# A change to a kernel

A Trainium2 kernel in Tile. Each change is traced through the code before it is run; then its result is given, and at the end why.

## The reference

~~~python
import jax, jax.numpy as jnp
from jax import lax
import numpy as np
D_MODEL = 1024
BATCH = 1
SEQ = 512
DEPTH = 1
CHUNK = 64
Q_BLOCK = 128
N_META = 16
SB_HEADS = 8
SB_HEAD_DIM = 64
GLA_HEADS = 4
GLA_HEAD_DK = 128
GLA_HEAD_DV = 256
GATE_RANK = 16
GATE_TAU = 16.0
D_FF = 2816
CONV_W = 3
N_BRANCHES = 2
EPS = 1e-6
SB_WIDTH = SB_HEADS * SB_HEAD_DIM
GLA_K_WIDTH = GLA_HEADS * GLA_HEAD_DK
GLA_V_WIDTH = GLA_HEADS * GLA_HEAD_DV
IN_WIDTHS = (SB_WIDTH, SB_WIDTH, SB_WIDTH, GLA_K_WIDTH, GLA_K_WIDTH, GLA_V_WIDTH, GLA_V_WIDTH, GATE_RANK, N_BRANCHES * D_MODEL)
IN_TOTAL = 3 * SB_WIDTH + 2 * GLA_K_WIDTH + 2 * GLA_V_WIDTH + GATE_RANK + N_BRANCHES * D_MODEL
kernel_name = "hybrid_stickbreak_gla_convffn_block"
def _rmsnorm(x, g):
    xf = x.astype(jnp.float32)
    y = xf * lax.rsqrt(jnp.mean(xf * xf, axis=-1, keepdims=True) + EPS)
    return (y * g.astype(jnp.float32)).astype(x.dtype)
def _split_cols(a, widths):
    outs, start = [], 0
    for w in widths:
        outs.append(a[..., start:start + w])
        start += w
    return outs
def _heads(a, n_heads):
    b, l, _ = a.shape
    return a.reshape(b, l, n_heads, -1).transpose(0, 2, 1, 3)
def _stick_breaking(q, k, v):
    b, h, lp, dh = q.shape
    nb = lp // Q_BLOCK
    scale = dh ** -0.5
    kpos = jnp.arange(lp)
    qb = q.reshape(b, h, nb, Q_BLOCK, dh).transpose(2, 0, 1, 3, 4)
    def block(args):
        qi, i = args
        z = jnp.einsum('bhqd,bhkd->bhqk', qi, k).astype(jnp.float32) * scale
        qpos = i * Q_BLOCK + jnp.arange(Q_BLOCK)
        strict = kpos[None, :] < qpos[:, None]
        u = jnp.where(strict, jax.nn.log_sigmoid(-z), 0.0)
        tail = lax.cumsum(u, axis=3, reverse=True) - u
        w = jnp.where(strict, jnp.exp(jax.nn.log_sigmoid(z) + tail), 0.0)
        return jnp.einsum('bhqk,bhkd->bhqd', w.astype(v.dtype), v)
    out = lax.map(block, (qb, jnp.arange(nb)))
    return out.transpose(1, 2, 0, 3, 4).reshape(b, h, lp, dh)
def _gla(q, k, v, g):
    b, h, lp, dk = q.shape
    dv = v.shape[-1]
    nc = lp // CHUNK
    def to_chunks(a):
        return a.reshape(b, h, nc, CHUNK, a.shape[-1]).transpose(2, 0, 1, 3, 4)
    qc, kc, vc, gc = to_chunks(q), to_chunks(k), to_chunks(v), to_chunks(g)
    causal = jnp.tril(jnp.ones((CHUNK, CHUNK), dtype=bool))
    def step(state, inp):
        qi, ki, vi, gi = inp
        cum = jnp.cumsum(gi, axis=2)
        diff = cum[:, :, :, None, :] - cum[:, :, None, :, :]
        decay = jnp.exp(jnp.where(causal[None, None, :, :, None], diff, -jnp.inf))
        att = jnp.einsum('bhtd,bhsd,bhtsd->bhts', qi, ki, decay)
        o = jnp.einsum('bhts,bhsv->bhtv', att, vi) + jnp.einsum('bhtd,bhdv->bhtv', qi * jnp.exp(cum), state)
        last = cum[:, :, -1:, :]
        state = jnp.exp(last[:, :, 0, :])[..., None] * state + jnp.einsum('bhsd,bhsv->bhdv', ki * jnp.exp(last - cum), vi)
        return state, o
    state0 = jnp.zeros((b, h, dk, dv), jnp.float32)
    _, oc = lax.scan(step, state0, (qc, kc, vc, gc))
    return oc.transpose(1, 2, 0, 3, 4).reshape(b, h, lp, dv)
def _causal_dwconv(a, w, bias):
    a_p = jnp.pad(a, ((0, 0), (CONV_W - 1, 0), (0, 0)))
    y = lax.conv_general_dilated(a_p, w[:, None, :].astype(a.dtype), window_strides=(1,), padding='VALID',
                                 dimension_numbers=('NWC', 'WIO', 'NWC'), feature_group_count=a.shape[-1])
    return y + bias.astype(a.dtype)
def setup_inputs(seed: int = 0) -> dict:
    key = jax.random.key(seed)
    ks = jax.random.split(key, 20)
    f32 = jnp.float32
    def nrm(k, shape, scale):
        return jax.random.normal(k, shape, f32) * scale
    def gain(k, n):
        return 1.0 + 0.02 * jax.random.normal(k, (DEPTH, n), f32)
    return {
        "x": nrm(ks[0], (BATCH, SEQ, D_MODEL), 1.0),
        "meta_tokens": nrm(ks[1], (N_META, D_MODEL), 1.0),
        "norm_mix_pre": gain(ks[2], D_MODEL),
        "w_in": nrm(ks[3], (DEPTH, D_MODEL, IN_TOTAL), D_MODEL ** -0.5),
        "w_gk_up": nrm(ks[4], (DEPTH, GATE_RANK, GLA_K_WIDTH), GATE_RANK ** -0.5),
        "b_gk": nrm(ks[5], (DEPTH, GLA_K_WIDTH), 0.1),
        "gla_head_norm": gain(ks[6], GLA_HEAD_DV),
        "w_sb_out": nrm(ks[7], (DEPTH, SB_WIDTH, D_MODEL), SB_WIDTH ** -0.5),
        "w_gla_out": nrm(ks[8], (DEPTH, GLA_V_WIDTH, D_MODEL), GLA_V_WIDTH ** -0.5),
        "w_o": nrm(ks[9], (DEPTH, D_MODEL, D_MODEL), D_MODEL ** -0.5),
        "norm_mix_post": gain(ks[10], D_MODEL),
        "norm_ffn_pre": gain(ks[11], D_MODEL),
        "w_ffn_up": nrm(ks[12], (DEPTH, D_MODEL, D_FF), D_MODEL ** -0.5),
        "w_ffn_gate": nrm(ks[13], (DEPTH, D_MODEL, D_FF), D_MODEL ** -0.5),
        "conv_w": nrm(ks[14], (DEPTH, CONV_W, D_FF), CONV_W ** -0.5),
        "conv_b": nrm(ks[15], (DEPTH, D_FF), 0.02),
        "w_ffn_down": nrm(ks[16], (DEPTH, D_FF, D_MODEL), D_FF ** -0.5),
        "norm_ffn_post": gain(ks[17], D_MODEL),
    }
def reference(x, meta_tokens, norm_mix_pre, w_in, w_gk_up, b_gk, gla_head_norm, w_sb_out, w_gla_out, w_o,
              norm_mix_post, norm_ffn_pre, w_ffn_up, w_ffn_gate, conv_w, conv_b, w_ffn_down, norm_ffn_post):
    b, s, _ = x.shape
    L = s + N_META
    Lp = -(-L // Q_BLOCK) * Q_BLOCK
    meta = jnp.broadcast_to(meta_tokens[None].astype(x.dtype), (b, N_META, D_MODEL))
    h = jnp.concatenate([meta, x], axis=1)
    for l in range(DEPTH):
        hn = _rmsnorm(h, norm_mix_pre[l])
        hn_p = jnp.pad(hn, ((0, 0), (0, Lp - L), (0, 0)))
        proj = hn_p @ w_in[l]
        sb_q, sb_k, sb_v, g_q, g_k, g_v, g_r, g_lr, merge = _split_cols(proj, IN_WIDTHS)
        sb = _stick_breaking(_heads(sb_q, SB_HEADS), _heads(sb_k, SB_HEADS), _heads(sb_v, SB_HEADS))
        sb = sb.transpose(0, 2, 1, 3).reshape(b, Lp, SB_WIDTH)[:, :L]
        glog = jax.nn.log_sigmoid((g_lr @ w_gk_up[l] + b_gk[l]).astype(jnp.float32)) / GATE_TAU
        gq = _heads(g_q, GLA_HEADS).astype(jnp.float32) * (GLA_HEAD_DK ** -0.5)
        gk = _heads(g_k, GLA_HEADS).astype(jnp.float32)
        gv = _heads(g_v, GLA_HEADS).astype(jnp.float32)
        o = _gla(gq, gk, gv, _heads(glog, GLA_HEADS))
        o = _rmsnorm(o, gla_head_norm[l])
        o = o.transpose(0, 2, 1, 3).reshape(b, Lp, GLA_V_WIDTH)[:, :L].astype(h.dtype)
        o = o * jax.nn.silu(g_r[:, :L])
        gates = jax.nn.sigmoid(merge[:, :L])
        gate_sb, gate_gla = gates[..., :D_MODEL], gates[..., D_MODEL:]
        mix = (gate_sb * (sb @ w_sb_out[l]) + gate_gla * (o @ w_gla_out[l])) @ w_o[l]
        h = h + _rmsnorm(mix, norm_mix_post[l])
        hn = _rmsnorm(h, norm_ffn_pre[l])
        up = hn @ w_ffn_up[l]
        act = jax.nn.gelu(_causal_dwconv(up, conv_w[l], conv_b[l]), approximate=True)
        ffn = (act * (hn @ w_ffn_gate[l])) @ w_ffn_down[l]
        h = h + _rmsnorm(ffn, norm_ffn_post[l])
    return h[:, N_META:]
_drawn_inputs = setup_inputs
def setup_inputs(seed=0):
    import zlib
    import numpy as np
    out = dict(_drawn_inputs(seed))
    spreads = {}
    factors = {'gla_head_norm': 4.892,
     'norm_mix_post': 3.547,
     'norm_ffn_pre': 3.407,
     'conv_b': 4.79,
     'norm_ffn_post': 4.973}
    for name, (base, spread) in spreads.items():
        noise = np.random.default_rng([zlib.crc32(name.encode()), seed]).standard_normal(out[name].shape)
        drawn = base * np.exp(spread * noise) if base else spread * noise
        out[name] = __import__('jax').numpy.asarray(drawn.astype(out[name].dtype))
    for name, factor in factors.items():
        out[name] = (out[name] * factor).astype(out[name].dtype)
    return out
~~~

## The kernel

This version passes the check below. Parts that the changes do not touch are left out, as marked.

~~~python
import math
from contextlib import ExitStack
import concourse.bass as bass
import concourse.tile as tile
from concourse import mybir
from concourse.masks import make_identity
from concourse._compat import with_exitstack
F32 = mybir.dt.float32
F32R = mybir.dt.float32r
I32 = mybir.dt.int32
AF = mybir.ActivationFunctionType
ALU = mybir.AluOpType
PSUM = bass.MemoryType.PSUM
P = 128
D = 1024
KT = D // P
NM = 16
SEQ = 512
T = NM + SEQ
# ... lines 20 to 25 stand in the diff
FF = 2816
FT = FF // P
EPS = 1e-6
SET_LN_EXP = 6
C_SBQ, C_SBK, C_SBV = 0, 512, 1024
C_GQ, C_GK, C_GV, C_GR, C_LR = 1536, 2048, 2560, 3584, 4608
C_MSB, C_MGLA = 4624, 5648
CHUNKS = [(0, 128), (128, 128), (256, 128), (384, 128), (512, 16)]
LEVELS = (64, 32, 16, 8, 4, 2, 1)
@with_exitstack
def block_kernel(ctx: ExitStack, tc: tile.TileContext, x, meta_tokens, norm_mix_pre, w_in, w_gk_up, b_gk,
                 gla_head_norm, w_sb_out, w_gla_out, w_o, norm_mix_post, norm_ffn_pre, w_ffn_up,
                 w_ffn_gate, conv_w, conv_b, w_ffn_down, norm_ffn_post, out):
    nc = tc.nc
    pe, act, dve, pool, sp = nc.tensor, nc.scalar, nc.vector, nc.gpsimd, nc.sync
    x = x[0]
    out = out[0]
    w_in, w_gk_up, w_sb_out, w_gla_out, w_o = w_in[0], w_gk_up[0], w_sb_out[0], w_gla_out[0], w_o[0]
    w_up, w_gate, w_down = w_ffn_up[0], w_ffn_gate[0], w_ffn_down[0]
    conv_w = conv_w[0]
    psm = ctx.enter_context(tc.tile_pool(name="psm", bufs=2, space=PSUM))
    pss = ctx.enter_context(tc.tile_pool(name="pss", bufs=4, space=PSUM))
    cst = ctx.enter_context(tc.tile_pool(name="cst", bufs=1))
    wp = ctx.enter_context(tc.tile_pool(name="wp", bufs=3))
    def mmt(name):
        return psm.tile([P, 1024], F32, tag="mm", name=name)
    def pst(name):
# ... lines 53 to 59 stand in the diff
        if hi_out is None:
# ... lines 61 to 94 stand in the diff
        dve.tensor_tensor(out=lo, in0=src, in1=f32(hi), op=ALU.subtract)
    def split_v(hi, lo, src):
        dve.tensor_copy(hi, src)
        dve.tensor_tensor(out=lo, in0=src, in1=f32(hi), op=ALU.subtract)
    def tables(n):
        return act.add_instruction(mybir.InstLoadActFuncSet(
            act_func_set_id=n, name=nc.get_next_instruction_name(), engine=mybir.EngineType.Activation, ins=[], outs=[]))
    def sigmoid(pl, x, m, nm, bufs=1):
        e = pl.tile(list(x.shape), F32, tag="lse", name=f"lse{nm}", bufs=bufs)
        act.activation(e, x, AF.Abs)
        if m is not None:
            dve.tensor_scalar(out=m, in0=x, scalar1=0.0, scalar2=None, op0=ALU.min)
        act.activation(e, e, AF.Exp, scale=-1.0)
        act.activation(e, e, AF.Ln, bias=1.0)
        if m is not None:
            dve.tensor_tensor(out=e, in0=m, in1=e, op=ALU.subtract)
        else:
# ... lines 112 to 117 stand in the diff
    tri = cst.tile([P, P], F32R, name="tri")
    neg1 = cst.tile([P, P], F32R, name="neg1")
    ucum = cst.tile([P, P], F32, name="ucum")
    tmpc = cst.tile([P, P], F32, name="tmpc")
    pool.memset(tmpc, -1.0)
    pool.tensor_copy(neg1, tmpc)
    pool.affine_select(out=tmpc, in_=tmpc, compare_op=ALU.is_ge, fill=0.0, base=0, pattern=[[-1, P]], channel_multiplier=1)
    pool.tensor_copy(tri, tmpc)
    pool.memset(ucum, 1.0 / 16.0)
    pool.affine_select(out=ucum, in_=ucum, compare_op=ALU.is_ge, fill=0.0, base=0, pattern=[[1, P]], channel_multiplier=-1)
    g3bc = cst.tile([P, D], F32, name="g3bc")
    ghbc = cst.tile([P, GV], F32, name="ghbc")
    cw = cst.tile([P, 4, FT], F32, name="cw")
    p1 = ExitStack()
    ph = p1.enter_context(tc.tile_pool(name="ph", bufs=1))
    hnh = ph.tile([P, KT, T], F32R, name="hnh")
# ... lines 134 to 148 stand in the diff
            junk = p0.tile([P, D], F32, tag="junk", name=f"junk{i}", bufs=1)
# ... lines 150 to 157 stand in the diff
                for k in range(4):
                    c = (4 * b + k) * P
                    pe.transpose(tv[:, k, :], xs[:rows, c : c + P], ident[:rows, :rows])
                split(hnh[:, 4 * b : 4 * b + 4, t_lo : t_lo + rows], hnl[:, 4 * b : 4 * b + 4, t_lo : t_lo + rows], tv)
    p2 = ExitStack()
    po_ = p2.enter_context(tc.tile_pool(name="po_", bufs=1, side="right"))
    oh = po_.tile([P, 8, TQ], F32R, name="oh")
    ol = po_.tile([P, 8, TQ], F32R, name="ol")
    act.dma_start(ghbc, gla_head_norm[0].partition_broadcast(P))
    with ExitStack() as pgs:
        pgc = pgs.enter_context(tc.tile_pool(name="pgc", bufs=1))
        mk = {}
        for h in LEVELS:
            m = pgc.tile([P, 264], F32, name=f"mk{h}")
            pool.memset(m, 1.0)
            v4 = m[:, :256].rearrange("p (c b i) -> p c b i", c=4, i=h)
            pool.affine_select(out=v4, in_=v4, compare_op=ALU.is_ge, fill=0.0, base=0,
                               pattern=[[0, 4], [-2 * h, 64 // h], [0, h]], channel_multiplier=1)
            pool.affine_select(out=v4, in_=v4, compare_op=ALU.is_ge, fill=0.0, base=h - 1,
                               pattern=[[0, 4], [2 * h, 64 // h], [0, h]], channel_multiplier=-1)
            if h <= 8:
                vt = m[:, 256:264].rearrange("p (b i) -> p b i", i=h)
                pool.affine_select(out=vt, in_=vt, compare_op=ALU.is_ge, fill=0.0, base=-112,
                                   pattern=[[-2 * h, 8 // h], [0, h]], channel_multiplier=1)
                pool.affine_select(out=vt, in_=vt, compare_op=ALU.is_ge, fill=0.0, base=112 + h - 1,
                                   pattern=[[2 * h, 8 // h], [0, h]], channel_multiplier=-1)
            mk[h] = m
        mkd = pgc.tile([P, T], F32, name="mkd")
        pool.memset(mkd, 1.0)
        vd = mkd[:, :512].rearrange("p (c t) -> p c t", c=4)
        pool.affine_select(out=vd, in_=vd, compare_op=ALU.is_equal, fill=0.0, base=0, pattern=[[0, 4], [-1, P]], channel_multiplier=1)
        pool.affine_select(out=mkd[:, 512:], in_=mkd[:, 512:], compare_op=ALU.is_equal, fill=0.0, base=-112,
                           pattern=[[-1, 16]], channel_multiplier=1)
        G = pgc.tile([P, 5, 512], F32, name="G")
        with tc.tile_pool(name="plr", bufs=2) as plr:
            wst = plr.tile([P, KT, 48], F32R, name="wst", bufs=1)
            pool.memset(f32(wst), 0.0)
            rlr = plr.tile([P, KT, RANK], F32, name="rlr", bufs=1)
            act.dma_start(rlr, cols(w_in, C_LR, RANK))
            act.copy(wst[:, :, 0:RANK], rlr)
            dve.tensor_tensor(out=wst[:, :, 32 : 32 + RANK], in0=rlr, in1=f32(wst[:, :, 0:RANK]), op=ALU.subtract)
            wg = plr.tile([P, 512], F32R, name="wg", bufs=1)
            pool.memset(f32(wg), 0.0)
            rwg = plr.tile([RANK, 512], F32, name="rwg", bufs=1)
            act.dma_start(rwg, w_gk_up)
            for q in (0, 32, 96):
                dve.tensor_copy(wg[q : q + RANK, :], rwg)
            dve.tensor_tensor(out=wg[64 : 64 + RANK, :], in0=rwg, in1=f32(wg[0:RANK, :]), op=ALU.subtract)
            bbc = plr.tile([P, 512], F32, name="bbc", bufs=1)
            act.dma_start(bbc, b_gk[0].partition_broadcast(P))
            pt = mmt("pt_lr")
            segs = [(pt[:48, 512 - SPLIT : 512], 0, SPLIT), (pt[:48, 512 : 512 + T - SPLIT], SPLIT, T)]
            for k in range(KT):
                for b, xx in enumerate((hnh, hnl)):
                    for dst, lo, hi in segs:
                        pe.matmul(dst, wst[:, k, :], xx[:, k, lo:hi], start=k == 0 and b == 0, stop=k == KT - 1 and b == 1)
            lr = pt[:, 512 - SPLIT : 512 + T - SPLIT]
            gst = plr.tile([P, T], F32R, name="gst", bufs=1)
            pool.memset(f32(gst), 0.0)
            act.copy(gst[0:RANK], lr[0:RANK])
            act.copy(gst[64 : 64 + RANK], lr[0:RANK])
            act.copy(gst[96 : 96 + RANK], lr[32 : 32 + RANK])
            dve.tensor_tensor(out=gst[32 : 32 + RANK], in0=lr[0:RANK], in1=f32(gst[0:RANK]), op=ALU.subtract)
            for c, (t, n) in enumerate(CHUNKS):
                pc = pst(f"pg{c}")
                pe.matmul(pc[:n], gst[:, t : t + n], wg, start=True, stop=True)
                X = plr.tile([P, 512], F32, tag="X", name=f"X{c}")
                dve.tensor_tensor(out=X[:n], in0=pc[:n], in1=bbc[:n], op=ALU.add)
                e = plr.tile([P, 512], F32, tag="e", name=f"e{c}")
                act.activation(e[:n], X[:n], AF.Abs)
                act.activation(e[:n], e[:n], AF.Exp, scale=-1.0)
                act.activation(e[:n], e[:n], AF.Ln, bias=1.0)
                dve.scalar_tensor_tensor(out=G[:n, c, :], in0=X[:n], scalar=0.0, in1=e[:n], op0=ALU.min, op1=ALU.subtract)
# ... lines 231 to 243 stand in the diff
        sr = pg.tile([P, 8, TQ], F32, name="sr")
        def gla(h, k, q, vT):
            pt = mmt(f"cum{h}")
            for c, (t, n) in enumerate(CHUNKS):
                pe.matmul(pt[:, t : t + n], G[:n, c, h * P : (h + 1) * P], ucum[:n, :n], start=True, stop=True)
            cum = pg.tile([P, T], F32, tag="cum", name=f"cum{h}", bufs=1)
            act.copy(cum, pt[:, :T])
            attT = pg.tile([P, T], F32, tag="attT", name=f"attT{h}", bufs=1)
            pool.memset(attT, 0.0)
            for lv in LEVELS:
                n = 512 if lv >= 16 else T
                nb = n // (2 * lv)
                cv = cum[:, :n].rearrange("p (b l) -> p b l", l=2 * lv)
                Dt = pg.tile([P, T], F32, tag="D", name=f"D{h}_{lv}", bufs=2)
                dv = Dt[:, :n].rearrange("p (b l) -> p b l", l=2 * lv)
                dve.tensor_tensor(out=dv, in0=cv, in1=cv[:, :, lv - 1 : lv].broadcast_to([P, nb, 2 * lv]), op=ALU.subtract)
                act.activation(dv[:, :, lv:], dv[:, :, lv:], AF.Exp)
                act.activation(dv[:, :, :lv], dv[:, :, :lv], AF.Exp, scale=-1.0)
                kt = pg.tile([P, T], F32, tag="kt", name=f"kt{h}_{lv}", bufs=2)
                pool.memset(kt, 0.0)
                qt = pg.tile([P, 264], F32, tag="qt", name=f"qt{h}_{lv}", bufs=2)
# ... lines 265 to 268 left out
                dve.tensor_tensor(out=ktv[:, :, :lv], in0=kv[:, :, :lv], in1=dv[:, :, :lv], op=ALU.mult)
                dve.tensor_tensor(out=qtv, in0=qv[:, :, lv:], in1=dv[:, :, lv:], op=ALU.mult)
                pl = pst(f"pl{h}_{lv}")
                for c in range(4):
                    pe.matmul(pl[:, c * 64 : c * 64 + 64], kt[:, c * P : (c + 1) * P], qt[:, c * 64 : c * 64 + 64], start=True, stop=True)
                if n == T:
                    pe.matmul(pl[:, 256:264], kt[:, 400:528], qt[:, 256:264], start=True, stop=True)
# ... lines 276 to 296 left out
            eq = pg.tile([P, T], F32, tag="D", name=f"eq{h}", bufs=2)
# ... lines 298 to 305 left out
            kd = pg.tile([P, T], F32, tag="D", name=f"kd{h}", bufs=2)
# ... lines 307 to 317 left out
            ss = pg.tile([P, 5], F32, tag="ss", name=f"gss{h}", bufs=2)
            dve.memset(ss, 1.0)
            junk = pg.tile([P, GV], F32, tag="gj", name=f"gj{h}", bufs=1)
            S = None
            for c, (t, n) in enumerate(CHUNKS):
                po = pst(f"po{h}_{c}")
                ops = [(ah[:, t : t + n], vh[:, c, :]), (ah[:, t : t + n], vl[:, c, :]), (al[:, t : t + n], vh[:, c, :])]
                if c:
                    a, b = qh[:, t - P : t - P + n], ql[:, t - P : t - P + n]
                    ops += [(a, Sh), (a, Sl), (b, Sh)]
                for i, (a, b) in enumerate(ops):
                    pe.matmul(po[:n, :GV], a, b, start=i == 0, stop=i == len(ops) - 1)
                act.activation(junk[:n], po[:n, :GV], AF.Square, accum_out=ss[:n, c : c + 1])
                dve.tensor_copy(ob[:n, c, :], po[:n, :GV])
                if c < 4:
                    pu = pst(f"pu{h}_{c}")
                    a, b = kh[:, c * P : (c + 1) * P], kl[:, c * P : (c + 1) * P]
                    for i, (aa, bb) in enumerate(((a, vh), (a, vl), (b, vh))):
                        pe.matmul(pu[:, :GV], aa, bb[:, c, :], start=i == 0, stop=i == 2)
                    Sn = pg.tile([P, GV], F32, tag="S", name=f"S{h}_{c}", bufs=2)
                    if c == 0:
                        dve.tensor_copy(Sn, pu[:, :GV])
                    else:
                        dve.scalar_tensor_tensor(out=Sn, in0=S, scalar=el[:, c : c + 1], in1=pu[:, :GV], op0=ALU.mult, op1=ALU.add)
                    S = Sn
                    Sh = pg.tile([P, GV], F32R, tag="Sh", name=f"Sh{h}_{c}", bufs=2)
                    Sl = pg.tile([P, GV], F32R, tag="Sl", name=f"Sl{h}_{c}", bufs=2)
# ... lines 345 to 351 stand in the diff
            for c0, ncs in ((0, 2), (2, 2), (4, 1)):
                tp = pst(f"ot{h}_{c0}")
                for c in range(ncs):
                    t, n = CHUNKS[c0 + c]
                    o = ob[:n, c0 + c, :]
                    dve.scalar_tensor_tensor(out=o, in0=o, scalar=r[:n, c0 + c : c0 + c + 1], in1=ghbc[:n], op0=ALU.mult, op1=ALU.mult)
                    for u in range(2):
                        pe.transpose(tp[:, (2 * u + c) * P : (2 * u + c) * P + n], o[:, u * P : (u + 1) * P], ident[:n, :n])
                t, e = CHUNKS[c0][0], CHUNKS[c0 + ncs - 1][0] + CHUNKS[c0 + ncs - 1][1]
                lo = max(t, T0)
                d = (slice(None), slice(2 * h, 2 * h + 2), slice(lo - T0, e - T0))
                g = pg.tile([P, 2, 256], F32, tag="gated", name=f"gated{h}_{c0}", bufs=1)[:, :, : e - lo]
                dve.tensor_tensor(out=g, in0=tp.rearrange("p (u t) -> p u t", u=2)[:, :, lo - t : e - t], in1=sr[d], op=ALU.mult)
                split(oh[d], ol[d], g)
# ... lines 366 to 368 left out
            if h + 1 < GH:
                kqv = gla_proj(h + 1)
    pm = p1.enter_context(tc.tile_pool(name="pm", bufs=1))
    sbh = pm.tile([P, 4, T], F32R, name="sbh")
    sbl = pm.tile([P, 4, T], F32R, name="sbl")
    tg = pm.tile([P, 8, TQ], F32, name="tg")
# ... lines 375 to 387 stand in the diff
                o, n = slice(64 * hd, 64 * hd + 64), slice(64 - 64 * hd, 128 - 64 * hd)
                pool.memset(f32(hi[n, hd, :]), 0.0)
                pool.memset(f32(lo[n, hd, :]), 0.0)
# ... lines 391 to 397 stand in the diff
            vl = pa.tile([P, 5, P], F32R, tag="vl", name=f"svl{j}", bufs=2)
            tp = pst(f"svt{j}")
            for c in range(4):
                pe.transpose(tp[:, c * P : (c + 1) * P], vT[:, c * P : (c + 1) * P], ident)
            split(vh[:, 0:4, :], vl[:, 0:4, :], tp.rearrange("p (c v) -> p c v", c=4))
            tp = pst(f"svu{j}")
            pe.transpose(tp[:16, :P], vT[:, 512:528], ident)
            split(vh[:16, 4, :], vl[:16, 4, :], tp[:16, :P])
            return (*r, vh, vl)
        def logits(dst, k, q, hd, ks, qs, st):
            for i, (a, b) in enumerate(((k[0], q[0]), (k[0], q[1]), (k[1], q[0]))):
                pe.matmul(dst, a[:, ks], b[:, hd, qs], start=st and i == 0, stop=False, skip_group_check=True)
        def softplus(z, n, rows, nm, i):
            e = pa.tile([P, 512], F32, tag="e", name=f"e{nm}", bufs=2)
            act.activation(e[:rows, :n], z, AF.Abs)
            act.activation(e[:rows, :n], e[:rows, :n], AF.Exp, scale=-1.0)
            act.activation(e[:rows, :n], e[:rows, :n], AF.Ln, bias=1.0)
            v = pa.tile([P, 512], F32, tag="v", name=f"v{nm}", bufs=2)
            dve.scalar_tensor_tensor(out=v[:rows, :n], in0=z, scalar=0.0, in1=e[:rows, :n], op0=ALU.max, op1=ALU.add)
            return v
        def strict(ap, base, pattern):
            pool.affine_select(out=ap, in_=ap, compare_op=ALU.is_ge, fill=0.0, base=base, pattern=pattern, channel_multiplier=-1)
        def parts(src, tag, nm, rows, n, shape, bufs=1):
            hi = pa.tile(shape, F32R, tag=tag + "h", name=f"{tag}h{nm}", bufs=bufs)
            lo = pa.tile(shape, F32R, tag=tag + "l", name=f"{tag}l{nm}", bufs=bufs)
            split_v(hi[:rows, :n], lo[:rows, :n], src)
            return hi, lo
        def two(dst, lhs, hl, c1):
            for i in range(2):
                pe.matmul(dst, lhs, hl[i][c1], start=False, stop=False, skip_group_check=True)
        def weights(z, rows, n, nm, masks, tag, bufs):
# ... lines 429 to 432 left out
        def sb(j, kh, kl, qh, ql, vh, vl):
# ... lines 434 to 452 left out
            v3 = softplus(z3, 288, P, f"3{j}", 3)
# ... lines 454 to 471 left out
            for hd in range(2):
                R = S(64 * hd, 64 * hd + 64)
                act.copy(sbh[R, j, 0:16], pm16[:64, 16 * hd : 16 * hd + 16])
                dve.tensor_tensor(out=sbl[R, j, 0:16], in0=pm16[:64, 16 * hd : 16 * hd + 16], in1=f32(sbh[R, j, 0:16]), op=ALU.subtract)
            for hd in range(2):
# ... lines 477 to 479 left out
                for i in (2, 1, 0):
                    t = max(i * P, NM)
                    n = T - t
                    nm = f"{i}{j}_{hd}"
                    z = pst(f"z{nm}")[:, :n]
                    logits(z, k, q, hd, S(i * P, i * P + P), S(t, T), True)
                    vi = softplus(z, n, P, nm, i)
                    dg = i * P + P - t
                    strict(vi[:, :dg], t - i * P - 1, [[1, dg]])
                    vp = parts(vi[:, :n], f"v{i}", nm, P, n, [P, n])
                    two(z, tri, vp, (S(0, P), S(0, n)))
                    for ip, pp in done:
                        two(z[:, ip * P - t :], neg1, pp, (S(0, P), S(0, T - ip * P)))
                    two(z[:, 384 - t :], neg1, c3p, (S(0, P), S(144 * hd, 144 * hd + 144)))
                    done.append((i, vp))
                    wts.append((i, t, weights(z, P, n, nm, lambda w: strict(w[:, :dg], t - i * P - 1, [[1, dg]]), f"w{i}", 1)))
                po = pst(f"po{j}_{hd}")
                first = True
                for i, t, wt in reversed(wts):
                    for a, b in ((vh, wt[0]), (vl, wt[0]), (vh, wt[1])):
                        pe.matmul(po[:64, t - NM :], a[:, i, R], b, start=first, stop=False, skip_group_check=True)
                        first = False
                for a, b in ((vh, w3[0]), (vl, w3[0]), (vh, w3[1])):
                    pe.matmul(po[:64, 384 - NM :], a[:, 3, R], b[:, 144 * hd : 144 * hd + 144], start=False, stop=False, skip_group_check=True)
                for a, b in ((vh, ws[0]), (vl, ws[0]), (vh, ws[1])):
                    pe.matmul(po[:64, 512 - NM :], a[:16, 4, R], b[:16, 32 * hd + 16 : 32 * hd + 32], start=False, stop=True, skip_group_check=True)
# ... lines 506 to 514 stand in the diff
            sb(j, *r)
            if j < 3:
                r = sb_proj(j + 1)
            gated_gla(2 * j)
            gated_gla(2 * j + 1)
    p2.close()
    p2 = ExitStack()
    pr = p2.enter_context(tc.tile_pool(name="pr", bufs=1, side="right"))
    mh = pr.tile([P, 8, TQ], F32R, name="mh")
# ... lines 524 to 538 stand in the diff
    hb = pf.tile([P, 4, D], F32, name="hb")
    p3 = ExitStack()
    pn = p3.enter_context(tc.tile_pool(name="pn", bufs=1))
    h2h = pn.tile([P, KT, TQ], F32R, name="h2h")
    h2l = pn.tile([P, KT, TQ], F32R, name="h2l")
    act.dma_start(g3bc, norm_ffn_post[0].partition_broadcast(P))
    with tc.tile_pool(name="pw", bufs=1) as pw:
        g1bc = pw.tile([P, D], F32, name="g1bc")
        g2bc = pw.tile([P, D], F32, name="g2bc")
        act.dma_start(g1bc, norm_mix_post[0].partition_broadcast(P))
        act.dma_start(g2bc, norm_ffn_pre[0].partition_broadcast(P))
        cr = pw.tile([FT, 4, P], F32, name="cr")
        act.dma_start(cr[:, 0:3, :], conv_w.rearrange("r (m p) -> m r p", p=P))
        act.dma_start(cr[:, 3, :], conv_b[0].rearrange("(m p) -> m p", p=P))
        tp = pst("cwt")
# ... lines 554 to 571 stand in the diff
            dve.scalar_tensor_tensor(out=hh[:n], in0=pt[:n], scalar=r, in1=g1bc[:n], op0=ALU.mult, op1=ALU.mult)
            dve.tensor_tensor(out=hh[:n], in0=hh[:n], in1=xt[:n], op=ALU.add)
            hs = pw.tile([P, D], F32, tag="hs", name=f"hs{i}", bufs=2)
            ss2 = pw.tile([P, 1], F32, tag="ss2", name=f"wst{i}", bufs=2)
            act.activation(hs[:n], hh[:n], AF.Square, accum_out=ss2[:n])
            r = rstd_of(pw, ss2[:n], D, f"ffn{i}")
            dve.scalar_tensor_tensor(out=hs[:n], in0=hh[:n], scalar=r, in1=g2bc[:n], op0=ALU.mult, op1=ALU.mult)
            for b in range(2):
                tp = pst(f"ht{i}_{b}")
                tv = tp.rearrange("p (k t) -> p k t", k=4)[:, :, :n]
                for k in range(4):
                    c = (4 * b + k) * P
                    pe.transpose(tv[:, k, :], hs[:n, c : c + P], ident[:n, :n])
                split(h2h[:, 4 * b : 4 * b + 4, t : t + n], h2l[:, 4 * b : 4 * b + 4, t : t + n], tv)
    p2.close()
    pq = ctx.enter_context(tc.tile_pool(name="pq", bufs=1, side="right"))
    fh = pq.tile([P, FT, SEQ], F32R, name="fh")
# ... lines 589 to 606 stand in the diff
    with tc.issue_after(last_gelu.ins):
        tables(SET_LN_EXP)
    p3.close()
    with tc.tile_pool(name="pd", bufs=1) as pd:
        QC = 256
        wdh = pd.tile([P, FT, QC], F32R, name="wdh")
        wdl = pd.tile([P, FT, QC], F32R, name="wdl")
# ... lines 614 to 616 left out
        def down(c0, ncol, dsts):
            step = 1024 // ncol
            for k0 in range(0, FT, step):
                nk = min(step, FT - k0)
                wh, wl = load_w(w_down[k0 * P : (k0 + nk) * P, c0 : c0 + ncol].rearrange("(k p) m -> p k m", p=P), nk, f"d{c0}_{k0}")
                for kk in range(nk):
                    k = k0 + kk
                    for i in range(4):
                        t = slice(i * P, i * P + P)
                        for q, (a, b) in enumerate(((fh, wh), (fh, wl), (fl, wh))):
                            pe.matmul(dsts[i], a[:, k, t], b[:, kk, :], start=k == 0 and q == 0, stop=k == FT - 1 and q == 2)
        junk = pd.tile([P, 512], F32, name="dj")
        yb = pd.tile([P, 4, D], F32, name="yb")
        def stats(i, src, c0, q):
            n = src.shape[-1]
            act.activation(junk[:, :n], src, AF.Square, accum_out=ssq[:, i, q : q + 1])
            dve.tensor_tensor(out=yb[:, i, c0 : c0 + n], in0=src, in1=g3bc[:, c0 : c0 + n], op=ALU.mult)
# ... lines 634 to 640 left out
        for k0 in range(0, FT, 4):
            nk = min(4, FT - k0)
            load_w(w_down[k0 * P : (k0 + nk) * P, 768:].rearrange("(k p) m -> p k m", p=P), nk, f"e{k0}",
                   hi_out=wdh[:, k0 : k0 + nk, :], lo_out=wdl[:, k0 : k0 + nk, :])
        pl = [mmt("e01"), mmt("e23")]
        for i in range(4):
            dst = pl[i // 2][:, (i % 2) * 512 : (i % 2) * 512 + QC]
# ... lines 648 to 662 left out
def kernel(**inputs):
# ... lines 664 to 669 left out
    for name in _INS:
        a = _np.ascontiguousarray(inputs[name])
        arrays[f"in_{name}_dram"] = a
        args.append(nc.dram_tensor(f"in_{name}_dram", a.shape, mybir.dt.from_np(a.dtype), kind="ExternalInput").ap())
    for i, (shape, dtype) in enumerate(_OUTS):
        args.append(nc.dram_tensor(f"out_{i}_dram", shape, mybir.dt.from_np(_np.dtype(dtype)), kind="ExternalOutput").ap())
# ... lines 676 to 679 left out
~~~

## The check

Each version is built for the chip and then run in the instruction-level simulator with its race detector on. The run must end, and the outputs must be finite and agree with the reference within bounds. A version can fail by a data race, a semaphore race, a deadlock, NaN or inf, wrong values, a read of memory that it has not written, or a refusal by the build. The simulator fills memory that was never written with NaN and refuses most reads of bytes that still belong to an earlier tile. Tile gives a tile its slot at its first write; tiles of one tag take their slots in the order in which the code first writes them, while other ready work may be reordered; a deadlock over slots is found when the kernel is built. The race detector takes semaphore waits and drains, with what follows from them, as order. Queue order serves between TensorE's matmuls and transposes, except in the row-tile case below; on another engine it does not order a compute instruction's write after an earlier compute instruction's read, whatever the distance. It also counts as data races, when nothing orders them, two engines on one PSUM bank and 32-partition quadrant, reads included; two matmuls from different row tiles of one tiling mode into one bank and quadrant; and two Pool instructions in which different Q7 cores both read or both write the same 16 partitions, the cores being counted from each operand's start partition. A wait on an engine's compute instruction covers its earlier compute instructions. Most reads of SBUF or PSUM bytes last written under another tensor's name are refused, padding included.

## Change 1, to the kernel above

~~~diff
--- before.py
+++ after.py
@@ -20,6 +20,10 @@
 SPLIT = 272
 T0 = 14
 TQ = T - T0
+ALL = ((0, SPLIT), (SPLIT, T))
+LATE = ((T0, SPLIT), (SPLIT, T))
+OUTS = ((0, SPLIT - T0), (SPLIT - T0, TQ))
+FFNS = ((0, 256), (256, TQ))
 SBH, SBD = 8, 64
 GH, GK, GV = 4, 128, 256
 RANK = 16
@@ -53,7 +57,7 @@
         return pss.tile([P, 512], F32, tag="s", name=name)
     def f32(ap):
         return ap.bitcast(F32)
-    def load_w(src, nk, name, view=None, hi_out=None, lo_out=None):
+    def load_w(src, nk, name, hi_out=None, lo_out=None, lo_eng=pool):
         ncol = src.shape[-1]
         raw = wp.tile([P, nk, ncol], F32, tag="raw", name=f"raw_{name}")
         sp.dma_start(raw, src)
@@ -61,34 +65,33 @@
             hi_out = wp.tile([P, nk, ncol], F32R, tag="wh", name=f"wh_{name}", bufs=2)
             lo_out = wp.tile([P, nk, ncol], F32R, tag="wl", name=f"wl_{name}", bufs=2)
         act.copy(hi_out, raw)
-        pool.tensor_tensor(out=lo_out, in0=raw, in1=f32(hi_out), op=ALU.subtract)
+        lo_eng.tensor_tensor(out=lo_out, in0=raw, in1=f32(hi_out), op=ALU.subtract)
         return hi_out, lo_out
     def cols(w, c0, n=P):
         return w[:, c0 : c0 + n].rearrange("(k p) m -> p k m", p=P)
-    def proj(w, xh, xl, t0, name, off=0, apart=False):
+    def proj(w, xh, xl, segs, name, apart=False):
         wh, wl = w
-        nk = wh.shape[1]
-        m = wh.shape[2]
+        nk, m = wh.shape[1], wh.shape[2]
+        (l0, l1), (_, l2) = segs
         pt = mmt(f"pt_{name}")
-        segs = [(pt[:m, 512 - SPLIT + t0 : 512], t0, SPLIT), (pt[:m, 512 : 512 + T - SPLIT], SPLIT, T)]
+        segs = [(pt[:m, 512 - l1 + l0 : 512], l0, l1), (pt[:m, 512 : 512 + l2 - l1], l1, l2)]
         steps = [(k, a, b) for k in range(nk) for a, b in ((wh, xh), (wh, xl), (wl, xh))]
         for grp in ([[s] for s in segs] if apart else [segs]):
             for n, (k, a, b) in enumerate(steps):
                 for dst, lo, hi in grp:
-                    pe.matmul(dst, a[:, k, :], b[:, k, lo - off : hi - off], start=n == 0, stop=n == len(steps) - 1)
-        return pt[:m, 512 - SPLIT + t0 : 512 + T - SPLIT]
+                    pe.matmul(dst, a[:, k, :], b[:, k, lo:hi], start=n == 0, stop=n == len(steps) - 1)
+        return pt[:m, 512 - l1 + l0 : 512 + l2 - l1]
     def rstd_of(pl, ss, n, name):
         shp = list(ss.shape)
+        r0 = pl.tile(shp, F32, tag="rs_r", name=f"r0_{name}")
+        act.activation(r0, ss, AF.Ln, scale=1.0 / n, bias=epst[: shp[0]])
+        act.activation(r0, r0, AF.Exp, scale=-0.5)
         v = pl.tile(shp, F32, tag="rs_v", name=f"v_{name}")
-        dve.tensor_scalar(out=v, in0=ss, scalar1=1.0 / n, scalar2=EPS, op0=ALU.mult, op1=ALU.add)
-        r0 = pl.tile(shp, F32, tag="rs_r", name=f"r0_{name}")
-        act.activation(r0, v, AF.Ln)
-        act.activation(r0, r0, AF.Exp, scale=-0.5)
+        dve.tensor_scalar(out=v, in0=ss, scalar1=-0.5 / n, scalar2=-0.5 * EPS, op0=ALU.mult, op1=ALU.add)
         a = pl.tile(shp, F32, tag="rs_a", name=f"a_{name}")
         dve.tensor_tensor(out=a, in0=r0, in1=r0, op=ALU.mult)
         dve.tensor_tensor(out=a, in0=a, in1=v, op=ALU.mult)
-        dve.tensor_scalar(out=a, in0=a, scalar1=-0.5, scalar2=1.5, op0=ALU.mult, op1=ALU.add)
-        dve.tensor_tensor(out=a, in0=a, in1=r0, op=ALU.mult)
+        dve.scalar_tensor_tensor(out=a, in0=a, scalar=1.5, in1=r0, op0=ALU.add, op1=ALU.mult)
         return a
     def split(hi, lo, src):
         act.copy(hi, src)
@@ -112,6 +115,8 @@
             dve.scalar_tensor_tensor(out=e, in0=x, scalar=0.0, in1=e, op0=ALU.min, op1=ALU.subtract)
         act.activation(e, e, AF.Exp)
         return e
+    epst = cst.tile([P, 1], F32, name="epst")
+    dve.memset(epst, EPS)
     tables(SET_LN_EXP)
     ident = cst.tile([P, P], F32, name="ident")
     make_identity(nc, ident)
@@ -134,15 +139,15 @@
     hnl = ph.tile([P, KT, T], F32R, name="hnl")
     with tc.tile_pool(name="p0", bufs=2, side="right") as p0:
         g0bc = p0.tile([P, D], F32, name="g0bc", bufs=1)
-        xts = []
-        for i in range(5):
+        order = (1, 2, 0, 3, 4)
+        xts = {}
+        for i in order:
             rows = P if i else NM
-            xt = p0.tile([P, D], F32, name=f"xt{i}", bufs=1)
-            sp.dma_start(xt[:rows], x[(i - 1) * P : i * P, :] if i else meta_tokens)
-            if i == 0:
-                act.dma_start(g0bc, norm_mix_pre[0].partition_broadcast(P))
-            xts.append(xt)
-        for i in range(5):
+            xts[i] = p0.tile([P, D], F32, name=f"xt{i}", bufs=1)
+            sp.dma_start(xts[i][:rows], x[(i - 1) * P : i * P, :] if i else meta_tokens)
+            if i == 1:
+                sp.dma_start(g0bc, norm_mix_pre[0].partition_broadcast(P))
+        for i in order:
             rows = P if i else NM
             t_lo = NM + (i - 1) * P if i else 0
             xt = xts[i]
@@ -150,8 +155,12 @@
             ss = p0.tile([P, 1], F32, tag="ss", name=f"ss{i}")
             act.activation(junk[:rows], xt[:rows], AF.Square, accum_out=ss[:rows])
             r = rstd_of(p0, ss[:rows], D, f"in{i}")
-            xs = p0.tile([P, D], F32, tag="xs", name=f"xs{i}")
-            dve.scalar_tensor_tensor(out=xs[:rows], in0=xt[:rows], scalar=r, in1=g0bc[:rows], op0=ALU.mult, op1=ALU.mult)
+            xs = p0.tile([P, D], F32, tag="xs", name=f"xs{i}", bufs=3)
+            if i in (0, 3):
+                act.mul(xs[:rows], xt[:rows], r)
+                pool.tensor_tensor(out=xs[:rows], in0=xs[:rows], in1=g0bc[:rows], op=ALU.mult)
+            else:
+                dve.scalar_tensor_tensor(out=xs[:rows], in0=xt[:rows], scalar=r, in1=g0bc[:rows], op0=ALU.mult, op1=ALU.mult)
             for b in range(2):
                 tp = pst(f"tp{i}_{b}")
                 tv = tp.rearrange("p (k t) -> p k t", k=4)[:, :, :rows]
@@ -231,13 +240,13 @@
         def gla_proj(h):
             r = []
             for nm, c0, sc in (("k", C_GK + h * P, 1.0), ("q", C_GQ + h * P, GK ** -0.5)):
-                pt = proj(load_w(cols(w_in, c0), KT, f"g{nm}{h}"), hnh, hnl, 0, f"g{nm}{h}", apart=h == 0)
+                pt = proj(load_w(cols(w_in, c0), KT, f"g{nm}{h}"), hnh, hnl, ALL, f"g{nm}{h}", apart=h == 0)
                 t = pgc.tile([P, T], F32, tag=f"g{nm}", name=f"g{nm}{h}", bufs=2)
                 act.mul(t, pt, sc)
                 r.append(t)
             vT = pgc.tile([P, 2, T], F32, tag="gv", name=f"gv{h}", bufs=2)
             for u in range(2):
-                pt = proj(load_w(cols(w_in, C_GV + (2 * h + u) * P), KT, f"gv{h}_{u}"), hnh, hnl, 0, f"gv{h}_{u}")
+                pt = proj(load_w(cols(w_in, C_GV + (2 * h + u) * P), KT, f"gv{h}_{u}"), hnh, hnl, ALL, f"gv{h}_{u}")
                 act.copy(vT[:, u, :], pt)
             return (*r, vT)
         pg = pgs.enter_context(tc.tile_pool(name="pg", bufs=1))
@@ -345,7 +354,7 @@
                     split_v(Sh, Sl, S)
             r = rstd_of(pg, ss, GV, f"o{h}")
             for u in (2 * h, 2 * h + 1):
-                pt = proj(load_w(cols(w_in, C_GR + u * P), KT, f"gr{u}"), hnh, hnl, T0, f"gr{u}")
+                pt = proj(load_w(cols(w_in, C_GR + u * P), KT, f"gr{u}"), hnh, hnl, LATE, f"gr{u}")
                 act.copy(sr[:, u, :], pt)
                 e = sigmoid(pg, sr[:, u, :], None, f"r{u}")
                 dve.tensor_tensor(out=sr[:, u, :], in0=sr[:, u, :], in1=e, op=ALU.mult)
@@ -375,13 +384,13 @@
     with tc.tile_pool(name="pa", bufs=1) as pa:
         def sb_proj(j):
             r = []
-            pt = proj(load_w(cols(w_in, C_SBK + j * P), KT, f"sk{j}"), hnh, hnl, 0, f"sk{j}")
+            pt = proj(load_w(cols(w_in, C_SBK + j * P), KT, f"sk{j}"), hnh, hnl, ALL, f"sk{j}")
             hi = pa.tile([P, T], F32R, tag="kh", name=f"kh{j}", bufs=2)
             lo = pa.tile([P, T], F32R, tag="kl", name=f"kl{j}", bufs=2)
             split(hi, lo, pt)
             r += [hi, lo]
             sc = SBD ** -0.5
-            pt = proj(load_w(cols(w_in, C_SBQ + j * P), KT, f"sq{j}"), hnh, hnl, 0, f"sq{j}")
+            pt = proj(load_w(cols(w_in, C_SBQ + j * P), KT, f"sq{j}"), hnh, hnl, ALL, f"sq{j}")
             hi = pa.tile([P, 2, T], F32R, tag="qh", name=f"qh{j}", bufs=1)
             lo = pa.tile([P, 2, T], F32R, tag="ql", name=f"ql{j}", bufs=1)
             for hd in range(2):
@@ -391,7 +400,7 @@
                 act.mul(hi[o, hd, :], pt[o], sc)
                 dve.scalar_tensor_tensor(out=lo[o, hd, :], in0=pt[o], scalar=sc, in1=f32(hi[o, hd, :]), op0=ALU.mult, op1=ALU.subtract)
             r += [hi, lo]
-            pt = proj(load_w(cols(w_in, C_SBV + j * P), KT, f"sv{j}"), hnh, hnl, 0, f"sv{j}")
+            pt = proj(load_w(cols(w_in, C_SBV + j * P), KT, f"sv{j}"), hnh, hnl, ALL, f"sv{j}")
             vT = pa.tile([P, T], F32, tag="vT", name=f"vT{j}", bufs=1)
             act.copy(vT, pt)
             vh = pa.tile([P, 5, P], F32R, tag="vh", name=f"svh{j}", bufs=2)
@@ -506,9 +515,9 @@
                 act.copy(sbh[R, j, NM:], po[:64, :])
                 dve.tensor_tensor(out=sbl[R, j, NM:], in0=po[:64, :], in1=f32(sbh[R, j, NM:]), op=ALU.subtract)
         def gated_gla(j):
-            pt = proj(load_w(cols(w_in, C_MGLA + j * P), KT, f"mg{j}"), hnh, hnl, T0, f"mg{j}")
+            pt = proj(load_w(cols(w_in, C_MGLA + j * P), KT, f"mg{j}"), hnh, hnl, LATE, f"mg{j}")
             e = sigmoid(pa, pt, tg[:, j, :], f"g{j}")
-            pt = proj(load_w(cols(w_gla_out, j * P), 8, f"go{j}"), oh, ol, T0, f"go{j}", off=T0)
+            pt = proj(load_w(cols(w_gla_out, j * P), 8, f"go{j}"), oh, ol, OUTS, f"go{j}")
             dve.tensor_tensor(out=tg[:, j, :], in0=pt, in1=e, op=ALU.mult)
         r = sb_proj(0)
         for j in range(4):
@@ -524,15 +533,19 @@
     ml = pr.tile([P, 8, TQ], F32R, name="ml")
     woh = pr.tile([P, 8, D], F32R, name="woh")
     wol = pr.tile([P, 8, D], F32R, name="wol")
+    mst = pr.tile([P, 8, 34], F32R, name="mst")
+    pool.memset(f32(mst), 0.0)
     with tc.tile_pool(name="pc", bufs=2) as pc:
         for j in range(8):
-            pt = proj(load_w(cols(w_in, C_MSB + j * P), KT, f"ms{j}"), hnh, hnl, T0, f"ms{j}")
+            pt = proj(load_w(cols(w_in, C_MSB + j * P), KT, f"ms{j}"), hnh, hnl, LATE, f"ms{j}")
             m = pc.tile([P, TQ], F32, tag="m", name=f"m{j}")
             e = sigmoid(pc, pt, m, f"s{j}", 2)
-            pt = proj(load_w(cols(w_sb_out, j * P), 4, f"so{j}"), sbh, sbl, T0, f"so{j}")
+            pt = proj(load_w(cols(w_sb_out, j * P), 4, f"so{j}"), sbh, sbl, OUTS, f"so{j}")
             dve.tensor_tensor(out=e, in0=pt, in1=e, op=ALU.mult)
             dve.tensor_tensor(out=e, in0=e, in1=tg[:, j, :], op=ALU.add)
             split_v(mh[:, j, :], ml[:, j, :], e)
+            dve.tensor_copy(mst[:, j, 0:2], f32(mh[:, j, 0:2]))
+            dve.tensor_copy(mst[:, j, 32:34], f32(ml[:, j, 0:2]))
             load_w(cols(w_o, j * P), 8, f"o{j}", hi_out=woh[:, :, j * P : (j + 1) * P], lo_out=wol[:, :, j * P : (j + 1) * P])
     p1.close()
     pf = ctx.enter_context(tc.tile_pool(name="pf", bufs=1))
@@ -554,18 +567,31 @@
         for r in range(4):
             pe.transpose(tp[:, r * FT : (r + 1) * FT], cr[:, r, :], ident[:FT, :FT])
         act.copy(cw, tp[:, : 4 * FT].rearrange("p (r m) -> p r m", r=4))
-        for i in range(5):
-            n = P if i else NM - T0
-            t = (i - 1) * P + NM - T0 if i else 0
-            xt = pw.tile([P, D], F32, tag="xr", name=f"xr{i}", bufs=2)
-            act.dma_start(xt[:n], x[(i - 1) * P : i * P, :] if i else meta_tokens[T0:, :])
+        def mixed(i):
             pt = mmt(f"wo{i}")
+            n = P if i else 34
             for hf in range(2):
                 c = slice(hf * 512, hf * 512 + 512)
-                for k in range(8):
-                    for q, (a, b) in enumerate(((mh, woh), (mh, wol), (ml, woh))):
-                        pe.matmul(pt[:n, c], a[:, k, t : t + n], b[:, k, c], start=k == 0 and q == 0, stop=k == 7 and q == 2)
+                if i:
+                    t = (i - 1) * P + NM - T0
+                    ops = [(a[:, k, t : t + P], b[:, k, c]) for k in range(8) for a, b in ((mh, woh), (mh, wol), (ml, woh))]
+                else:
+                    ops = [(mst[:, k, :], b[:, k, c]) for k in range(8) for b in (woh, wol)]
+                for q, (a, b) in enumerate(ops):
+                    pe.matmul(pt[:n, c], a, b, start=q == 0, stop=q == len(ops) - 1)
+            return pt
+        for i in (1, 2, 3, 4, 0):
+            n = P if i else NM - T0
+            t = (i - 1) * P if i else SEQ
+            xt = pw.tile([P, D], F32, tag="xr", name=f"xr{i}", bufs=2)
+            act.dma_start(xt[:n], x[t : t + P, :] if i else meta_tokens[T0:, :])
+            pt = mixed(i)
             hh = hb[:, i - 1, :] if i else pw.tile([P, D], F32, tag="hs", name="h0", bufs=2)
+            if not i:
+                low = pw.tile([P, D], F32, tag="hs", name="low", bufs=2)
+                act.copy(low[:n], pt[32 : 32 + n])
+                dve.tensor_tensor(out=low[:n], in0=pt[:n], in1=low[:n], op=ALU.add)
+                pt = low
             ss = pw.tile([P, 1], F32, tag="ss", name=f"wss{i}", bufs=2)
             act.activation(hh[:n], pt[:n], AF.Square, accum_out=ss[:n])
             r = rstd_of(pw, ss[:n], D, f"mix{i}")
@@ -589,18 +615,20 @@
     fl = pq.tile([P, FT, SEQ], F32R, name="fl")
     with tc.tile_pool(name="pu", bufs=2) as pu:
         for m in range(FT):
-            pt = proj(load_w(cols(w_up, m * P), KT, f"up{m}"), h2h, h2l, T0, f"up{m}", off=T0, apart=m < 2)
+            pt = proj(load_w(cols(w_up, m * P), KT, f"up{m}"), h2h, h2l, FFNS, f"up{m}", apart=m < 2)
             y = pu.tile([P, SEQ], F32, tag="y", name=f"cy{m}")
-            act.activation(y, pt[:, 2:TQ], AF.Identity, scale=cw[:, 2, m : m + 1], bias=cw[:, 3, m : m + 1])
-            dve.scalar_tensor_tensor(out=y, in0=pt[:, 1 : TQ - 1], scalar=cw[:, 1, m : m + 1], in1=y, op0=ALU.mult, op1=ALU.add)
-            dve.scalar_tensor_tensor(out=y, in0=pt[:, 0:SEQ], scalar=cw[:, 0, m : m + 1], in1=y, op0=ALU.mult, op1=ALU.add)
+            act.activation(y, pt[:, 0:SEQ], AF.Identity, scale=cw[:, 2, m : m + 1], bias=cw[:, 3, m : m + 1])
+            for r, d in ((1, 1), (0, 2)):
+                c = cw[:, r, m : m + 1]
+                dve.scalar_tensor_tensor(out=y[:, d:], in0=pt[:, : SEQ - d], scalar=c, in1=y[:, d:], op0=ALU.mult, op1=ALU.add)
+                dve.scalar_tensor_tensor(out=y[:, :d], in0=pt[:, TQ - d :], scalar=c, in1=y[:, :d], op0=ALU.mult, op1=ALU.add)
             last_gelu = act.activation(y, y, AF.Gelu_apprx_tanh)
             wh, wl = load_w(cols(w_gate, m * P), KT, f"ga{m}")
             pg_ = pst(f"ga{m}")
             for lo, hi in ((0, 256), (256, 512)) if m < 2 else ((0, 512),):
                 for k in range(KT):
                     for q, (a, b) in enumerate(((wh, h2h), (wh, h2l), (wl, h2h))):
-                        pe.matmul(pg_[:, lo:hi], a[:, k, :], b[:, k, NM - T0 + lo : NM - T0 + hi], start=lo == 0 and k == 0 and q == 0,
+                        pe.matmul(pg_[:, lo:hi], a[:, k, :], b[:, k, lo:hi], start=lo == 0 and k == 0 and q == 0,
                                   stop=k == KT - 1 and q == 2, skip_group_check=True)
             dve.tensor_tensor(out=y, in0=pg_, in1=y, op=ALU.mult)
             split(fh[:, m, :], fl[:, m, :], y)
~~~

### Trace

1. The hunks, in order.
   - Constants `ALL`, `LATE`, `OUTS`, `FFNS`: column ranges.
   - `load_w`: drops `view`, adds `lo_eng=pool`.
   - `proj`: takes `segs` in place of `t0` and `off`; touches the two banks of tag "mm".
   - `rstd_of`: Ln takes scale and bias from the new tile `epst`; the Newton step is rearranged.
   - `epst`: [P, 1] in `cst`, written by a DVE memset.
   - Input phase: order (1, 2, 0, 3, 4), `g0bc` loaded on sp, "xs" with 3 bufs, act and pool for blocks 0 and 3.
   - GLA and stick-breaking projections: `ALL` or `LATE`.
   - `gated_gla`: `LATE` over `hnh`, `OUTS` over `oh`.
   - Merge phase: new `mst` [P, 8, 34]; `LATE` over `hnh`, `OUTS` over `sbh`.
   - Output projection: `mixed`, order (1, 2, 3, 4, 0), meta columns moved to SEQ, new tile `low` of tag "hs".
   - FFN: `FFNS`, convolution with a wrapped tail, gate matmul at `b[:, k, lo:hi]`.

2. `proj` widths. `ALL` gives l0=0, l1=272, l2=528: destinations pt[240:512] and pt[512:768], return width 528. `LATE` gives pt[254:512] and pt[512:768], width 514. `OUTS` gives l0=0, l1=258, l2=514: the same destinations and the same width. `FFNS` gives pt[256:512] and pt[512:770], width 514. No destination crosses column 512, so each matmul stays inside one 2 KiB bank, as the Trainium skill's PSUM page demands. The shapes agree everywhere.

3. `rstd_of`. r0 = exp(-0.5·ln(ss/n + EPS)), v = -0.5(ss/n + EPS), a = r0²·v, then (a + 1.5)·r0. That equals the old r0·(1.5 - 0.5·r0²·(ss/n + EPS)). The bias `epst[: shp[0]]` covers the partitions of `ss`, and `dve.memset(epst, EPS)` stands before the first call. In the GLA call `ss` is [P, 5] and was preset by `dve.memset(ss, 1.0)`. Closed.

4. Input phase. Does any read meet a missing tile? `g0bc` is loaded after xt1 in program order and before the second loop. In block 0, `act.mul(xs[:rows], xt[:rows], r)` writes 16 rows and the pool multiply reads the same 16 rows; all operands are in SBUF, so Pool is legal. `t_lo` still follows i: block 0 gives 0:16, block 1 gives 16:144, block 4 gives 400:528. All of `hnh` is filled.

5. `gated_gla`. `oh` is [P, 8, TQ], written at `slice(lo - T0, e - T0)`, so its column 0 is token 14. The old call read lo - 14, that is 0:258 and 258:514. `OUTS` gives exactly these. Closed.

6. Merge phase, `proj(load_w(cols(w_sb_out, j * P), 4, f"so{j}"), sbh, sbl, OUTS, f"so{j}")`. Which token does column 0 of `sbh` hold? The tile is `sbh = pm.tile([P, 4, T], F32R, name="sbh")`, 528 columns. It is written by `act.copy(sbh[R, j, 0:16], pm16[...])` and `act.copy(sbh[R, j, NM:], po[:64, :])`. `po` is addressed by `t - NM`, so `sbh` column t is token t, and no T0 is taken off.
   - The old call passed t0 = T0 with off = 0 and read columns 14:272 and 272:528.
   - The new call reads 0:258 and 258:514.
   - Output column 0 stands for token 14 but gets sb of token 0. Column 257 stands for token 271 and gets 257. Column 513 stands for token 527 and gets 513.
   
   Every column is off by 14 tokens.

7. Does a later line undo the shift? `dve.tensor_tensor(out=e, in0=pt, in1=e, op=ALU.mult)` multiplies it by the gate of `LATE`, whose column 0 is token 14. Then `tg[:, j, :]`, also starting at token 14, is added. The result goes to `mh` and on to `w_o`. Nothing shifts it back. Columns 0:514 of `sbh` are all written, so the read is finite and allowed; only the values are wrong.

8. `mst`. The memset zeroes 34 columns; 0:2 get mh and 32:34 get ml at the meta columns. With `woh` and `wol` the PSUM rows 0:2 hold mh·w and rows 32:34 hold ml·w. `act.copy(low[:n], pt[32 : 32 + n])` and the DVE add combine them; only one DVE input is in PSUM. Every j fills its slice before `mixed(0)`. Correct values.

9. Space in the merge phase, in bytes per partition, tiles rounded to 32.
   - Right side: mh, ml 32896; woh, wol 65536; mst 1088; together 99520.
   - `cst`: epst 32, five [P, 128] tiles 2560, g3bc 4096, ghbc 1024, cw 352; together 8064.
   - `wp`: 12288 + 8192 + 8192 = 28672.
   - `ph` 33792; `pm` 16896 + 16448 = 33344; `pc` 4 × 2080 = 8320.
   
   The sum is 211712, against 208 KiB = 212992. It fits by 1280 bytes, on the skill's approximate figure for usable SBUF.

10. Tag "hs", 2 slots, in the last trip (i = 0). First writes go low, h0, hs0. hs0 needs the slot of `low`, whose last reader is `out=hh[:n], in0=pt[:n]`, which stands before the write of hs0 and does not depend on it. h0 keeps the other slot. No cycle.

11. FFN layout. `h2h` columns 0:512 hold the x tokens and 512:514 tokens 14 and 15, since t = (i - 1)·P or SEQ. With d=1, y[0] takes pt[513] (token 15). With d=2, y[0] and y[1] take pt[512] and pt[513] (tokens 14 and 15). The middle is y[s] from pt[s - d]. The `mh` reads at (i - 1)·128 + 2 and the rows x[t : t + P] fit. The gate reads 0:512. All correct.

12. Weighing. Ordering is left to Tile for every new access, and no race, cycle or unwritten read came up. The tight space sum of step 9 is a rival and it fits. The stick-breaking branch is displaced by 14 tokens on every schedule. Its random rows for tokens 14 apart are largely unrelated, so the mixer output, normalised and scaled by about 3.5, differs far beyond any rounding bound. The forecast is a run that ends with finite but wrong outputs, from `OUTS` over `sbh`.

Verdict before the run: it gives wrong values (chance of passing: 3 in 100).

### Result

The version gave wrong values.

~~~text
output 0 (1, 512, 1024): relative error 3.759e-01 (under 2e-2 is asked for); farthest at (0, 151, 916): -2.1754331588745117 for -14.075666427612305
~~~

## Trying a fix

Step 6 found this fault: `OUTS` over `sbh` and `sbl`, whose column 0 is token 0. The relative error 3.759e-01 at (0, 151, 916) in the finite output (1, 512, 1024) fits its 14-token displacement. The repair is `LATE` in that call.

~~~diff
--- before.py
+++ after.py
@@ -541,5 +541,5 @@
             m = pc.tile([P, TQ], F32, tag="m", name=f"m{j}")
             e = sigmoid(pc, pt, m, f"s{j}", 2)
-            pt = proj(load_w(cols(w_sb_out, j * P), 4, f"so{j}"), sbh, sbl, OUTS, f"so{j}")
+            pt = proj(load_w(cols(w_sb_out, j * P), 4, f"so{j}"), sbh, sbl, LATE, f"so{j}")
             dve.tensor_tensor(out=e, in0=pt, in1=e, op=ALU.mult)
             dve.tensor_tensor(out=e, in0=e, in1=tg[:, j, :], op=ALU.add)
~~~

`LATE` reads columns 14:272 and 272:528 of `sbh` and `sbl`, so output column 0 is token 14, like the gate and `tg`. The destinations and the width 514 stay as they were, and no tile changes size. The space sum and the slot order are already shown to build and run. What remains is a second value error hidden by the first, in `mst`, the block order or the wrapped convolution; the trace found those correct. Chance of passing: 96 in 100.

The patched version passed the check.

The run confirms that `LATE` in this call cures the fault: the outputs now agree within the bound, with no refusal or race (the patched version was not run on a chip). Nothing of the change is given up but one range name, and no order is added. The printed lines show no second call to mend. The text before the run puts the relative error 3.759e-01 at (0, 151, 916), but the message gives that figure for output 0 as a whole; that index is only where the outputs lie farthest apart, and there the difference is about 11.90, or 0.845 of the second number. The pass covers the change as a whole; `mst`, the block order and the wrapped convolution were not tested alone.

## Why change 1 failed

The rule is the column layout fixed by the code's own writes: a range passed to `proj` must count columns of the operand it is passed with. `OUTS` suits `oh`, whose writes subtract T0; those of `sbh` and `sbl` do not. Before the change the call passed `T0` with `off=0`, and that protected it. The error is in the program's addresses, so a chip would compute the same misaligned product (not run).

The trace in hindsight. The forecast was right. Step 6 decided it, by comparing the writes of `sbh` with the range that `OUTS` reads; step 7 showed that nothing shifts the result back. Step 1 is false where it says "the two banks of tag "mm"": each [P, 1024] F32 tile spans two banks and the pool has bufs=2, so the tag covers four. Step 2's claim per matmul is unaffected. Step 9's sum recounts to 211712 bytes with about 1,200 spare. The first result, which compares outputs, already settled that the build found room and that no slot cycle stopped it, the doubts of steps 9 and 10. The pass of the patched version bears out the value checks of steps 3, 4, 5, 8 and 11 as far as the outputs show them. Step 12's statement that rows 14 tokens apart are "largely unrelated" was an estimate; the size of the error bears out only that the output moves far beyond the bound.

To carry over. When a change replaces a start and an offset argument by named column ranges, check for each call which token column 0 of that operand's tile holds, from the lines that write it; equal widths do not show that the ranges match.
